# A change to a kernel

A Trainium2 kernel in Tile. Each change is traced through the code before it is run; then its result is given, and at the end why.

## The inputs

From the reference program:

~~~python
D_MODEL = 1024
BATCH = 1
SEQ = 1024
DEPTH = 2
N_A_LAYERS = (DEPTH + 1) // 2
N_B_LAYERS = DEPTH // 2
DEEPNORM_ALPHA = (2.0 * DEPTH) ** 0.25
DEEPNORM_BETA = (8.0 * DEPTH) ** -0.25
LN_EPS = 1e-5
RMS_EPS = 1e-5
GLA_HEADS = 4
GLA_DK_TOTAL = D_MODEL // 2
GLA_DV_TOTAL = D_MODEL
GLA_DK = GLA_DK_TOTAL // GLA_HEADS
GLA_DV = GLA_DV_TOTAL // GLA_HEADS
GLA_GATE_RANK = 16
GLA_GATE_TAU = 16.0
GLA_CHUNK = 64
GLA_IN = 2 * GLA_DK_TOTAL + 2 * GLA_DV_TOTAL + GLA_GATE_RANK
SWA_GROUPS = ((128, 1), (512, 4), (2048, 16))
SWA_N_GROUPS = len(SWA_GROUPS)
SWA_HEAD_DIM = 128
SWA_Q_HEADS = 8
SWA_KV_HEADS = 2
SWA_REP = SWA_Q_HEADS // SWA_KV_HEADS
SWA_OUT = SWA_Q_HEADS * SWA_HEAD_DIM
SWA_Q_TOTAL = SWA_N_GROUPS * SWA_OUT
SWA_IN = SWA_Q_TOTAL + SWA_OUT
SWA_KV_HALF = SWA_N_GROUPS * SWA_KV_HEADS * SWA_HEAD_DIM
SWA_KV_TOTAL = 2 * SWA_KV_HALF
SWA_BLOCK = 128
ROPE_THETA = 10000.0
N_MIXERS = 2
RMS_EPS_2 = 1e-6
Q_BLOCK = 128
MAX_POS_OFFSET = 4096
DA_HEADS = 8
def setup_inputs(seed=0):
    out = dict(first_inputs(seed))
    for name, value in second_inputs(seed + 1).items():
        if name != "x":
            out[name + "_2"] = value
    return out
def setup_inputs(seed=0):
    import zlib
    import numpy as np
    out = dict(_drawn_inputs(seed))
    spreads = {}
    factors = {'gla_w_a2': 2.706,
     'gla_b_a2': 6.492,
     'gla_norm_g': 8.0,
     'norm_g0_2': 6.451,
     'lam_q1_2': 7.681,
     'lam_k1_2': 5.957,
     'lam_q2_2': 5.891,
     'lam_k2_2': 8.0,
     'subln_g_2': 6.041,
     'ada_b1_2': 5.0,
     'norm_g1_2': 8.0,
     'q_a_norm_g_2': 8.0,
     'kv_a_norm_g_2': 8.0,
     'final_norm_g_2': 2.965}
    for name, (base, spread) in spreads.items():
        noise = np.random.default_rng([zlib.crc32(name.encode()), seed]).standard_normal(out[name].shape)
        drawn = base * np.exp(spread * noise) if base else spread * noise
        out[name] = __import__('jax').numpy.asarray(drawn.astype(out[name].dtype))
    for name, factor in factors.items():
        out[name] = (out[name] * factor).astype(out[name].dtype)
    return out
~~~

## The kernel

This version passes the check below. Parts that the changes do not touch are left out, as marked.

~~~python
import math
from collections import deque
from contextlib import ExitStack
import numpy as _np
import concourse.bass as bass
from concourse import mybir
F32 = mybir.dt.float32
F32R = mybir.dt.float32r
U8 = mybir.dt.uint8
I32 = mybir.dt.int32
AF = mybir.ActivationFunctionType
OP = mybir.AluOpType
AX = mybir.AxisListType.X
PSUM = bass.MemoryType.PSUM
# ... lines 15 to 28 left out
class Fill:
    def __init__(self):
        self.units, self.cur, self.tag, self.done, self.credit = deque(), deque(), None, set(), 0.0
    def add(self, *units):
        self.units.extend(units)
    def step(self):
        if not self.cur:
            if not self.units:
                return None
            u = self.units.popleft()
            u.prep()
            if self.units:
                self.units[0].prep()
            self.cur, self.tag = deque(u.pieces), u.tag
        f, cost = self.cur.popleft()
        f()
        if not self.cur:
            self.done.add(self.tag)
        return cost
    def give(self, ns):
        self.credit += ns
        while self.credit > 0:
            c = self.step()
            if c is None:
                self.credit = 0.0
                return
            self.credit -= c
    def need(self, tag):
        while tag not in self.done:
            if self.step() is None:
                raise KeyError(tag)
# ... lines 60 to 65 stand in the diff
    def prep(self):
        if self.w is None:
            self.w = self._prep()
class Kern:
    def __init__(self, tc, A, out, stop):
        self.tc, self.nc, self.A, self.out, self.stop = tc, tc.nc, A, out, stop
    def dram(self, name, shape):
        return self.nc.dram_tensor(name, shape, F32).ap()
    def lo(self, eng, out, src, hi):
        eng.tensor_tensor(out, src, hi.bitcast(F32), op=OP.subtract)
    def mm3(self, ps, l, r, first, last):
        mm = self.nc.tensor.matmul
        mm(ps, l[0], r[0], start=first, stop=False)
        mm(ps, l[0], r[1], start=False, stop=False)
        mm(ps, l[1], r[0], start=False, stop=last)
    def wunit(self, src, kts=8, mean=None):
        nc, wp = self.nc, self.wp
        raw = wp.tile([128, kts, 128], F32, name="wraw", bufs=2)
# ... lines 84 to 86 left out
        hi = wp.tile([128, kts, 128], F32R, name="whi", bufs=2)
        lo = wp.tile([128, kts, 128], F32R, name="wlo", bufs=2)
# ... lines 89 to 91 left out
    def wwide(self, pool, src, bufs, kt=8):
        nc = self.nc
        hi = pool.tile([128, kt, 256], F32R, name="wvhi", bufs=bufs)
        lo = pool.tile([128, kt, 256], F32R, name="wvlo", bufs=bufs)
        st = min(kt, 2)
# ... lines 97 to 102 left out
    def u_t(self, tag, wfn, evac, x=None, kts=8, halves=(0, 1)):
        u = Unit(tag, wfn)
        ps = {}
        def piece(hf, kt):
            xh, xl = x or (self.xh, self.xl)
# ... lines 108 to 114 stand in the diff
            for kt in range(kts):
                u.pieces.append((lambda hf=hf, kt=kt: piece(hf, kt), 650))
        return u
    def u_v(self, tag, wfn, evac, sts=range(8), x=None, kts=8, sel=None):
        u = Unit(tag, wfn)
        ps = {}
        def piece(st, k0):
            xh, xl = x or (self.xh, self.xl)
            if k0 == 0:
# ... lines 124 to 132 stand in the diff
        for st in sts:
            for k0 in range(0, kts, 2):
                u.pieces.append((lambda st=st, k0=k0: piece(st, k0), 655))
        return u
    def u_gate(self, h, src, pool):
        def evac(hf, s, ps):
            z = pool.tile([128, 512], F32, name="zt", bufs=2)
            (self.nc.vector.tensor_copy if hf else self.nc.scalar.copy)(z, ps)
            self.nc.sync.dma_start(self.zd[h, :, s], z)
        return self.u_t(("g", h), lambda: self.wunit(src), evac)
    def vec(self, name, j=0, n=1):
        o = VOFF[name][0] + j
        return self.vecs[:, o:o + n]
    def build(self):
        tc, nc, A = self.tc, self.nc, self.A
        with ExitStack() as ctx:
            self.cp = cp = ctx.enter_context(tc.tile_pool(name="const", bufs=1))
            self.xp = ctx.enter_context(tc.tile_pool(name="xt", bufs=1))
# ... lines 151 to 158 stand in the diff
            self.ones_r = cp.tile([128, 128], F32R, name="ones_r")
            self.cv = cp.tile([128, 4], F32, name="cv")
            self.mods = cp.tile([128, 2, 24], F32, name="mods")
# ... lines 162 to 189 left out
    def gla(self):
        tc, nc, A = self.tc, self.nc, self.A
        V, S, G, T = nc.vector, nc.scalar, nc.gpsimd, nc.tensor
        with ExitStack() as ctx:
# ... lines 194 to 196 left out
            gp = early.enter_context(tc.tile_pool(name="gla1", bufs=1))
# ... lines 198 to 200 left out
            wa = gp.tile([128, 8, 128], F32R, name="wa")
            V.memset(wa.bitcast(F32), 0.0)
            S.copy(wa[:, :, 0:16], war)
            self.lo(V, wa[:, :, 32:48], war, wa[:, :, 0:16])
            for hf in range(2):
                for kt in range(8):
# ... lines 207 to 214 stand in the diff
            nc.sync.dma_start(wa2[0:16, :], A["gla_wa2"])
# ... lines 216 to 219 left out
            for li in range(7):
                G.tensor_copy(masks[:, li * 256:li * 256 + 256].rearrange("p (c i) -> p c i", i=64),
                              mraw[:, li:li + 1, :].to_broadcast([128, 4, 64]))
            alr = g0.tile([64, 1024], F32, name="alr")
            for hf in range(2):
# ... lines 225 to 236 stand in the diff
                return self.u_t(("q", h), lambda: self.wunit(A["gla_wq"][h]), lambda hf, s, ps: V.tensor_scalar(
                    qT[h][:, s], ps, 128.0 ** -0.5, None, op0=OP.mult))
            def u_k(h):
                kT[h] = gp.tile([128, 1024], F32, name="kT", bufs=2)
                return self.u_t(("k", h), lambda: self.wunit(A["gla_wk"][h]), lambda hf, s, ps: S.copy(kT[h][:, s], ps))
            def u_vv(h):
                v[h] = gp.tile([128, 8, 256], F32, name="v")
                return self.u_v(("v", h), lambda: self.wwide(gp, A["gla_wv"][h], 1),
                                lambda st, ps: (S.copy if st % 2 else V.tensor_copy)(v[h][:, st, :], ps))
            def u_g(h):
                return self.u_gate(h, A["gla_wg"][h], gp)
            fill.add(u_q(0), u_k(0))
            for h in range(4):
# ... lines 250 to 261 stand in the diff
        V, S, G, T = nc.vector, nc.scalar, nc.gpsimd, nc.tensor
# ... lines 263 to 266 left out
        for hf in range(2):
# ... lines 268 to 272 left out
        S.activation(ab, ab, AF.Exp, scale=-1.0)
        S.activation(ab, ab, AF.Ln, bias=self.one)
        V.tensor_tensor(la, la, ab, op=OP.subtract)
# ... lines 276 to 280 left out
        for hf in range(2):
# ... lines 282 to 319 left out
        S.activation(e, e, AF.Exp, scale=tau)
        kh = gp.tile([128, 1024], F32, name="ktl", bufs=2)
        V.tensor_tensor(kh, kT, e, op=OP.mult)
        e = gp.tile([128, 1024], F32, name="e", bufs=2)
        S.activation(e, b, AF.Exp, scale=tau)
        qh = gp.tile([128, 1024], F32, name="la")
        G.tensor_tensor(qh, qT, e, op=OP.mult)
# ... lines 327 to 331 left out
        for hf in range(2):
            pt = pp.tile([128, 4, 128], F32, name="ms")
# ... lines 334 to 337 left out
        st = None
        for hf in range(2):
# ... lines 340 to 345 left out
                    pu = pp.tile([128, 256], F32, name="ms")
# ... lines 347 to 352 left out
                    nst = gp.tile([128, 256], F32, name="st", bufs=2)
# ... lines 354 to 359 left out
            pr = pp.tile([128, 512], F32, name="ms")
# ... lines 361 to 368 left out
            rs = gp.tile([128, 512], F32, name="rs")
            S.activation(rs, pr, AF.Ln, bias=self.eps5, scale=1.0 / 256.0)
            S.activation(rs, rs, AF.Exp, scale=-0.5)
            for d in range(2):
                y = gp.tile([128, 512], F32, name="y", bufs=2)
# ... lines 374 to 401 stand in the diff
                part = gp.tile([128, 2], F32, name="part")
                for hf in range(2):
                    raw = gp.tile([128, 512], F32, name="xa", bufs=2)
                    nc.sync.dma_start(raw, A[("gla_won", "swa_won")[i]][kt, :, half(hf)])
# ... lines 406 to 412 stand in the diff
        V.tensor_tensor(lp, lam[:, 0:4:2, :], lam[:, 1:4:2, :], op=OP.mult)
        ls = gp.tile([128, 2], F32, name="ls")
        V.tensor_reduce(ls, lp, AX, OP.add)
        S.activation(ls, ls, AF.Exp)
# ... lines 417 to 425 left out
        for hf in range(2):
            s = half(hf)
            pi_ = gp.tile([128, 512], I32, name="xb")
            nc.sync.dma_start(pi_, A["positions"][:, s].to_broadcast([128, 512]))
            ang = gp.tile([128, 512], F32, name="xc")
            V.tensor_copy(ang, pi_)
            V.tensor_scalar(ang, ang, inv[:, 0:1], None, op0=OP.mult)
            for f in range(2):
                k = gp.tile([128, 512], F32, name="xb")
                r = gp.tile([128, 512], F32, name="xa", bufs=2)
# ... lines 436 to 445 left out
                else:
                    V.tensor_scalar(r, r, lim, -lim, op0=OP.min, op1=OP.max)
# ... lines 448 to 453 stand in the diff
        ctx = ExitStack()
        bx = ctx.enter_context(tc.tile_pool(name=name, bufs=2, side="right", reuse_waits="tile"))
        pp = ctx.enter_context(tc.tile_pool(name=name + "ps", bufs=2, space=PSUM, side="right", reuse_waits="tile"))
        octx = ExitStack()
        bo = octx.enter_context(tc.tile_pool(name=name + "o", bufs=2, side="right", reuse_waits="tile"))
        mm2 = octx.enter_context(tc.tile_pool(name=name + "mm", bufs=2, space=PSUM, side="right", reuse_waits="tile"))
# ... lines 460 to 471 left out
            rs = bx.tile([128, 512], F32, name="rs")
# ... lines 473 to 475 left out
        def finish(hf, X, pst, last):
# ... lines 477 to 480 left out
            if ln is not None:
                if mod is not None:
                    pst = pp.tile([128, 512], F32, name="stat")
                for c in range(8):
                    x = X[c]
                    V.tensor_tensor(x, x, rs, op=OP.mult)
# ... lines 487 to 494 stand in the diff
                if mod is None:
                    return
                rs = rstd(pst, self.eps6)
            for c in range(8):
                t = bx.tile([128, 512], F32, name="t")
                V.tensor_tensor(t, X[c], rs, op=OP.mult)
                if mod is None:
                    V.tensor_scalar(t, t, self.vec("final_g", c), None, op0=OP.mult)
# ... lines 503 to 510 stand in the diff
        for hf in range(2):
            s = half(hf)
            oh, ol = [], []
            for kt in range(8):
# ... lines 515 to 524 left out
                oh.append(a)
                ol.append(b)
            mu = None
# ... lines 528 to 535 stand in the diff
            pst = pp.tile([128, 512], F32, name="stat")
# ... lines 537 to 567 left out
        class Rest:
            pass
# ... lines 570 to 582 stand in the diff
        tc, nc, A = self.tc, self.nc, self.A
        V, S, G, T = nc.vector, nc.scalar, nc.gpsimd, nc.tensor
        RES = (1, 4, 8)
        SWAP = ((0, 64, 64), (64, 0, 64))
        scale = 128.0 ** -0.5
        with ExitStack() as ctx:
            sp = ctx.enter_context(tc.tile_pool(name="swa", bufs=1, reuse_waits="tile"))
            band = sp.tile([128, 3, 128], F32, name="band")
            nc.sync.dma_start(band, A["swa_band"])
            sel = sp.tile([128, 4, 128], F32, name="sel")
# ... lines 593 to 623 left out
            pp = ctx.enter_context(tc.tile_pool(name="swps", bufs=2, space=PSUM, reuse_waits="tile"))
            K, Q, P, ST, OO = {}, {}, {}, {}, {}
            C = ap.tile([128, 1024], F32, name="C")
            Sn = ap.tile([128, 1024], F32, name="Sn")
            nc.sync.dma_start(C, A["swa_cos"])
            nc.sync.dma_start(Sn, A["swa_sin"])
            def u_rope(tag, store, src, name, g, bufs):
                def prep():
                    store[tag] = ap.tile([128, 1024], F32, name=name, bufs=bufs)
                    return self.wunit(src)
                def evac(hf, s, ps):
                    t1, t2 = self.rope(ap, ps, C, Sn, s, SWAP)
                    if g == 0:
                        V.tensor_tensor(store[tag][:, s], t1, t2, op=OP.add)
                    else:
                        r = RES[g]
                        n = 512 // r
                        d = store[tag].rearrange("p (r i) -> p i r", r=r)[:, n * hf:n * hf + n, :]
                        V.tensor_tensor(d, t1.rearrange("p (i r) -> p i r", r=r), t2.rearrange("p (i r) -> p i r", r=r),
                                        op=OP.add)
                return self.u_t(tag, prep, evac)
# ... lines 645 to 653 left out
            def stat(h, g, st, b):
# ... lines 655 to 657 left out
                if g == 1:
                    return st1[:, b // 2, st, b % 2:b % 2 + 1]
                return st2[:, b, st:st + 1]
            def scores(h, g):
                kv = h // 4
                fill.need(("q", h, g))
                if g == 0:
                    ST[h] = (ap.tile([128, 3, 2, 8], F32, name="N3"), ap.tile([128, 4, 2, 2], F32, name="st1"),
                             ap.tile([128, 8, 2], F32, name="st2"), ap.tile([128, 3, 8], F32, name="nm"))
                N3, st1, st2, nm = ST[h]
                lst, width = blocks[g]
                p = P[g] = ap.tile([128, width], F32, name=f"P{g}")
                q, k = Q[("q", h, g)], K[("k", kv, g)]
                for b2 in range(0, 8, 2):
                    sc = pp.tile([128, 2, 256], F32, name="sc")
# ... lines 673 to 713 left out
                D = ap.tile([128, 3, 8], F32, name="D")
# ... lines 715 to 743 left out
            def values(h, g, wts):
# ... lines 745 to 765 left out
                for b, prev, off, w_ in blocks[g][0]:
                    V.tensor_scalar(P[g][:, off:off + w_], P[g][:, off:off + w_], wts[g][:, b:b + 1], None, op0=OP.mult)
                    pt = pp.tile([128, 256], F32, name="pt", bufs=1)
                    for j in range(w_ // 128):
                        T.transpose(pt[:, j * 128:j * 128 + 128], P[g][:, off + j * 128:off + j * 128 + 128], self.ident)
                    PT = ap.tile([128, 256], F32, name="PT", bufs=3)
                    (V.tensor_copy if n % 2 else S.copy)(PT[:, :w_], pt[:, :w_])
                    n += 1
                    if prevs is not None:
                        flush()
                    prevs = (b, w_, PT)
                    fill.give(700)
                flush()
            fill = Fill()
            fill.add(*[u_rope(("k", 0, g), K, A["swa_wk"][g * 2], "K", g, 4) for g in range(3)])
            for h in range(8):
                for g in range(3):
                    fill.add(u_rope(("q", h, g), Q, A["swa_wq"][g * 8 + h], "q", g, 3))
                    if h == 3:
                        fill.add(u_rope(("k", 1, g), K, A["swa_wk"][g * 2 + 1], "K", g, 4))
                if h not in (0, 3):
                    fill.add(self.u_gate(h, A["swa_wg"][h], ap))
            fill.add(self.u_gate(0, A["swa_wg"][0], ap), self.u_gate(3, A["swa_wg"][3], ap))
            for g in range(3):
                scores(0, g)
            for h in range(8):
                wts = weights(h)
                for g in range(3):
                    values(h, g, wts)
                    if g == 2:
                        for hf in range(2):
                            s = half(hf)
                            y = ap.tile([128, 512], F32, name="y", bufs=2)
                            (V.tensor_copy if hf else S.copy)(y, OO[h][hf])
                            nc.sync.dma_start(self.od[h, :, s], y)
                    if h < 7:
                        scores(h + 1, g)
            fill.drain()
    def load_rope(self, p):
        C = p.tile([128, 1024], F32, name="C", bufs=1)
        Sn = p.tile([128, 1024], F32, name="Sn", bufs=1)
        self.nc.sync.dma_start(C, self.roped[0])
# ... lines 808 to 823 stand in the diff
        rows = (slice(0, 64), slice(64, 128))
        with ExitStack() as ctx:
            with tc.tile_pool(name="dav", bufs=1, reuse_waits="tile") as vp:
# ... lines 827 to 845 left out
            dp = ctx.enter_context(tc.tile_pool(name="da", bufs=1, reuse_waits="tile"))
            pp = ctx.enter_context(tc.tile_pool(name="daps", bufs=1, space=PSUM, reuse_waits="tile"))
# ... lines 848 to 850 left out
            QS, KH, KL, VH = {}, {}, {}, {}
            def u_q(h):
                def prep():
# ... lines 854 to 866 stand in the diff
                    KH[h] = [dp.tile([128, 1024], F32R, name=f"kh{c}", bufs=2) for c in range(2)]
                    KL[h] = dp.tile([128, 1024], F32R, name="kl", bufs=2)
                    return self.wunit(A["da_wk"][h])
                def evac(hf, s, ps):
                    t1, t2 = self.rope(dp, ps, C, Sn, s, self.SWAP64)
                    V.tensor_tensor(t1, t1, t2, op=OP.add)
                    for c in range(2):
                        a, b = rows[c], rows[1 - c]
                        S.copy(KH[h][c][a, s], t1[a])
                        V.tensor_copy(KH[h][c][b, s], t1[a])
                        self.lo(G, KL[h][a, s], t1[a], KH[h][c][a, s])
                return self.u_t(("k", h), prep, evac)
            def load_v(h):
                vr = dp.tile([128, 8, 128], F32, name="vr")
                nc.sync.dma_start(vr, self.vd[h // 2][:, :, (h % 2) * 128:(h % 2) * 128 + 128])
                vh = dp.tile([128, 8, 128], F32R, name="vh", bufs=2)
                vl = dp.tile([128, 8, 128], F32R, name="vl", bufs=2)
                S.copy(vh, vr)
                self.lo(G, vl, vr, vh)
                VH[h] = (vh, vl)
            fill = Fill()
            for h in range(8):
                fill.add(u_q(h), u_k(h))
                if h:
                    fill.add(self.u_gate(h - 1, A["da_wz"][h - 1], dp))
            fill.add(self.u_gate(7, A["da_wz"][7], dp))
            PT, PP, den = {}, {}, {}
            def pv(qb):
                h = qb // 4
                po = pp.tile([128, 512], F32, name="po")
                o, pr = po[:, 0:256], po[:, 256:512]
                vh, vl = VH[h]
                PTh, PTl = PT.pop(qb)
                for j in range(8):
                    self.mm3(o, (vh[:, j, :], vl[:, j, :]), (PTh[:, j, :], PTl[:, j, :]), j == 0, j == 7)
                sq = dp.tile([128, 256], F32, name="sq", bufs=2)
                S.activation(sq, o, AF.Square)
# ... lines 904 to 916 stand in the diff
                        fill.need(("k", h))
                        load_v(h)
                    q0 = t * 128
                    dn = dp.tile([128, 4], F32, name="den", bufs=2)
                    P = []
                    for c in range(2):
                        sc = pp.tile([128, 1024], F32, name="sc", bufs=2)
# ... lines 924 to 928 left out
                        p = dp.tile([128, 1024], F32, name="P", bufs=3)
                        S.activation(p, sc, AF.Exp, bias=dn[:, 2 + c:3 + c], accum_out=dn[:, c:c + 1])
                        P.append(p)
                    V.reciprocal(dn[:, 0:2], dn[:, 0:2])
                    V.tensor_tensor(dn[:, 1:2], dn[:, 1:2], self.nlam, op=OP.mult)
# ... lines 934 to 950 stand in the diff
        V, S, G, T = nc.vector, nc.scalar, nc.gpsimd, nc.tensor
        scale = 192.0 ** -0.5
        rows = (slice(0, 64), slice(64, 128))
        with ExitStack() as ctx:
            mp = ctx.enter_context(tc.tile_pool(name="mla", bufs=1, reuse_waits="tile"))
            ck = [mp.tile([128, 2, 1024], F32R, name=f"ck{i}") for i in range(2)]
            rot, qa, kp = [], [], []
            with tc.tile_pool(name="ml0", bufs=1, reuse_waits="tile") as p0:
# ... lines 959 to 961 left out
                    def prep():
                        if c not in w:
                            w[c] = self.wunit(A["mla_w"][first + c])
                        return w[c]
# ... lines 966 to 973 left out
                    ps = self.mmp.tile([128, 512], F32, name="mm")
# ... lines 975 to 991 left out
                    wr = self.wp.tile([128, 8, 128], F32, name="wraw", bufs=2)
                    nc.sync.dma_start(wr[:, :, 0:64], A["mla_wkp"])
                    nc.sync.dma_start(wr[:, :, 64:128], A["mla_wkp"])
                    wh = self.wp.tile([128, 8, 128], F32R, name="whi", bufs=2)
# ... lines 996 to 1019 left out
                mq = ctx.enter_context(tc.tile_pool(name="mlq", bufs=1, side="right", reuse_waits="tile"))
                rot += self.load_rope(mq)
                C, Sn = rot
                qa += [mq.tile([128, 3, 1024], F32R, name=f"qa{i}") for i in range(2)]
                kp += [mq.tile([128, 1024], F32R, name=f"kp{i}") for i in range(2)]
# ... lines 1025 to 1031 stand in the diff
                    S.copy(d[0][:, s], ps)
                    self.lo(V, d[1][:, s], ps, d[0][:, s])
                return evac
            def u_qp(pr):
                def prep():
                    QP[pr] = [ap.tile([128, 1024], F32R, name=f"qp{c}") for c in range(2)]
                    return self.wunit(A["mla_wqp"][pr], kts=3)
                def evac(hf, s, ps):
                    t1, t2 = self.rope(ap, ps, C, Sn, s, self.SWAP64)
                    V.tensor_tensor(t1, t1, t2, op=OP.add)
                    for c in range(2):
# ... lines 1043 to 1059 stand in the diff
                u._prep = prep
                return u
            fill = Fill()
            for h in range(8):
# ... lines 1064 to 1075 stand in the diff
                    self.mm3(o, (vh[:, j, vc], vl[:, j, vc]), (PTh[:, j, :], PTl[:, j, :]), j == 0, j == 7)
# ... lines 1077 to 1084 stand in the diff
                        fill.need(("qn", h))
                        if h % 2 == 0:
                            fill.need(("qp", h // 2))
                    c = h % 2
                    qp, qn, kn = QP[h // 2], QN[h], KN[h]
                    qsl = slice(t * 128, t * 128 + 128)
                    sc = pp.tile([128, 1024], F32, name="sc", bufs=2)
                    for hf in range(2):
                        s = half(hf)
                        T.matmul(sc[:, s], qp[c][:, qsl], kp[0][:, s], start=True, stop=False)
                        T.matmul(sc[:, s], qp[c][rows[c], qsl], kp[1][rows[c], s], start=False, stop=False)
                        self.mm3(sc[:, s], (qn[0][:, qsl], qn[1][:, qsl]), (kn[0][:, s], kn[1][:, s]), False, True)
# ... lines 1097 to 1119 stand in the diff
    return _np.ascontiguousarray(w.reshape(k // 128, 128, c // n, n).transpose(2, 1, 0, 3))
def _lay(i):
# ... lines 1122 to 1171 left out
    ms = []
# ... lines 1173 to 1195 left out
    A = {n: nc.dram_tensor("in_" + n, a.shape, mybir.dt.from_np(a.dtype), kind="ExternalInput").ap()
         for n, a in arrays.items()}
# ... lines 1198 to 1208 left out
~~~

## The check

Each version is built for the chip and then run in the instruction-level simulator with its race detector on. The run must end, and the outputs must be finite and agree with the reference within bounds. A version can fail by a data race, a semaphore race, a deadlock, NaN or inf, wrong values, a read of memory that it has not written, or a refusal by the build. The simulator fills memory that was never written with NaN and refuses most reads of bytes that still belong to an earlier tile. Tile gives a tile its slot at its first write; tiles of one tag take their slots in the order in which the code first writes them, while other ready work may be reordered; a deadlock over slots is found when the kernel is built. The race detector takes semaphore waits and drains, with what follows from them, as order. Queue order serves between TensorE's matmuls and transposes, except in the row-tile case below; on another engine it does not order a compute instruction's write after an earlier compute instruction's read, whatever the distance. It also counts as data races, when nothing orders them, two engines on one PSUM bank and 32-partition quadrant, reads included; two matmuls from different row tiles of one tiling mode into one bank and quadrant; and two Pool instructions in which different Q7 cores both read or both write the same 16 partitions, the cores being counted from each operand's start partition. A wait on an engine's compute instruction covers its earlier compute instructions. Most reads of SBUF or PSUM bytes last written under another tensor's name are refused, padding included.

## Change 1, to the kernel above

~~~diff
--- before.py
+++ after.py
@@ -60,6 +60,11 @@
     def drain(self):
         while self.step() is not None:
             pass
+class Parts:
+    def __init__(self, tiles, per):
+        self.tiles, self.per = tiles, per
+    def __call__(self, kt):
+        return self.tiles[kt // self.per][:, kt % self.per, :]
 class Unit:
     def __init__(self, tag, prep):
         self.tag, self._prep, self.w, self.pieces = tag, prep, None, []
@@ -108,7 +113,7 @@
             s = half(hf)
             if kt == 0:
                 ps[hf] = self.mmp.tile([128, 512], F32, name="mm")
-            self.mm3(ps[hf], (u.w[0][:, kt, :], u.w[1][:, kt, :]), (xh[:, kt, s], xl[:, kt, s]), kt == 0, kt == kts - 1)
+            self.mm3(ps[hf], (u.w[0][:, kt, :], u.w[1][:, kt, :]), (xh(kt)[:, s], xl(kt)[:, s]), kt == 0, kt == kts - 1)
             if kt == kts - 1:
                 evac(hf, s, ps[hf])
         for hf in halves:
@@ -124,9 +129,9 @@
                 ps[st] = self.mmp.tile([128, 256], F32, name="mm")
             for kt in (k0, k0 + 1):
                 if sel is None:
-                    pick = lambda t: t[:, kt, st * 128:st * 128 + 128]
+                    pick = lambda t: t(kt)[:, st * 128:st * 128 + 128]
                 else:
-                    pick = lambda t: sel(t[:, kt, :], st)
+                    pick = lambda t: sel(t(kt), st)
                 self.mm3(ps[st], (pick(xh), pick(xl)), (u.w[0][:, kt, :], u.w[1][:, kt, :]), kt == 0, kt == kts - 1)
             if k0 + 2 >= kts:
                 evac(st, ps[st])
@@ -151,8 +156,8 @@
             self.wp = ctx.enter_context(tc.tile_pool(name="w", bufs=2))
             self.mmp = ctx.enter_context(tc.tile_pool(name="mm", bufs=2, space=PSUM))
             ctx.enter_context(tc.manual_schedule(engines={mybir.EngineType.PE}))
-            self.xh = self.xp.tile([128, 8, 1024], F32R, name="xh")
-            self.xl = self.xp.tile([128, 8, 1024], F32R, name="xl")
+            self.xh, self.xl = (Parts([self.xp.tile([128, 4, 1024], F32R, name=f"{n}{i}") for i in range(2)], 4)
+                                for n in ("xh", "xl"))
             self.vecs = cp.tile([128, NVEC], F32, name="vecs")
             self.ident = cp.tile([128, 128], F32, name="ident")
             self.ones = cp.tile([128, 128], F32, name="ones")
@@ -207,8 +212,8 @@
                     s = half(hf)
                     raw = gp.tile([128, 512], F32, name="xraw", bufs=4)
                     nc.sync.dma_start(raw, A["xT"][kt, :, s])
-                    S.copy(self.xh[:, kt, s], raw)
-                    self.lo(V, self.xl[:, kt, s], raw, self.xh[:, kt, s])
+                    S.copy(self.xh(kt)[:, s], raw)
+                    self.lo(V, self.xl(kt)[:, s], raw, self.xh(kt)[:, s])
             nc.sync.dma_start(self.ident, A["ident"])
             wa2 = g0.tile([64, 512], F32, name="wa2")
             V.memset(wa2, 0.0)
@@ -225,12 +230,13 @@
                 s = half(hf)
                 ps = self.mmp.tile([128, 512], F32, name="mm")
                 for kt in range(8):
-                    T.matmul(ps, wa[:, kt, :], self.xh[:, kt, s], start=kt == 0, stop=False)
-                    T.matmul(ps, wa[:, kt, :], self.xl[:, kt, s], start=False, stop=kt == 7)
+                    T.matmul(ps, wa[:, kt, :], self.xh(kt)[:, s], start=kt == 0, stop=False)
+                    T.matmul(ps, wa[:, kt, :], self.xl(kt)[:, s], start=False, stop=kt == 7)
                 V.tensor_copy(alr[:, s], ps[:64])
             early.close()
             gp = ctx.enter_context(tc.tile_pool(name="gla", bufs=1, reuse_waits="tile"))
             fill = Fill()
+            self.sc = None
             qT, kT, v = {}, {}, {}
             def u_q(h):
                 qT[h] = gp.tile([128, 1024], F32, name="qT", bufs=2)
@@ -250,12 +256,14 @@
                 fill.need(("k", h))
                 fill.add(u_vv(h))
                 if h < 3:
-                    fill.add(u_q(h + 1), u_k(h + 1), u_g(h))
+                    ada = [self.u_ada(gp, pp, i // 6, i % 6) for i in range(4 * h, 4 * h + 4)]
+                    fill.add(ada[0], u_q(h + 1), ada[1], u_k(h + 1), ada[2], u_g(h), ada[3])
                 else:
                     fill.add(*[u_g(i) for i in range(3, 8)])
                 self.gla_core(gp, pp, fill, h, qT[h], kT[h], v[h], wa2, alr, masks)
-                if h < 3:
-                    self.extras(gp, pp, h)
+                if h == 2:
+                    fill.need(("ada", 1, 5))
+                    self.extras(gp)
             fill.drain()
     def gla_core(self, gp, pp, fill, h, qT, kT, v, wa2, alr, masks):
         nc = self.nc
@@ -374,28 +382,39 @@
                 V.scalar_tensor_tensor(y, o[d], self.vec("norm_g", 2 * h + d), rs, op0=OP.mult, op1=OP.mult)
                 nc.sync.dma_start(self.od[2 * h + d, :, s], y)
             fill.give(2500)
-    def extras(self, gp, pp, i):
+    def u_ada(self, gp, pp, i, t):
+        nc, A = self.nc, self.A
+        V, S, T = nc.vector, nc.scalar, nc.tensor
+        acc = {}
+        def prep():
+            if self.sc is None:
+                self.sc = gp.tile([128, 8], F32, name="sc")
+                S.activation(self.sc, self.vec("c", 0, 8), AF.Silu)
+            acc[0] = gp.tile([128, 512], F32, name="xb")
+            for kt in range(8):
+                raw = gp.tile([128, 512], F32, name="xa", bufs=2)
+                nc.sync.dma_start(raw, A[f"ada_w{i}"][kt, :, t * 512:t * 512 + 512])
+                if kt == 0:
+                    V.tensor_scalar(acc[0], raw, self.sc[:, 0:1], None, op0=OP.mult)
+                else:
+                    V.scalar_tensor_tensor(acc[0], raw, self.sc[:, kt:kt + 1], acc[0], op0=OP.mult, op1=OP.add)
+            return acc[0]
+        def piece():
+            pm = pp.tile([128, 512], F32, name="ms")
+            T.matmul(pm, self.ones, acc[0], start=True, stop=True)
+            d = gp.tile([128, 4, 128], F32, name="xc")
+            V.tensor_tensor(d, pm.rearrange("p (j n) -> p j n", n=128),
+                            self.ident[:, None, :].to_broadcast([128, 4, 128]), op=OP.mult)
+            col = gp.tile([128, 4], F32, name="col")
+            V.tensor_reduce(col, d, AX, OP.add)
+            V.tensor_tensor(self.mods[:, i, t * 4:t * 4 + 4], col, self.vec(f"ada_b{i}", t * 4, 4), op=OP.add)
+        u = Unit(("ada", i, t), prep)
+        u.pieces.append((piece, 858))
+        return u
+    def extras(self, gp):
         nc, A = self.nc, self.A
         V, S, G, T = nc.vector, nc.scalar, nc.gpsimd, nc.tensor
-        if i < 2:
-            sc = gp.tile([128, 8], F32, name="sc")
-            S.activation(sc, self.vec("c", 0, 8), AF.Silu)
-            for t in range(6):
-                acc = gp.tile([128, 512], F32, name="xb")
-                for kt in range(8):
-                    raw = gp.tile([128, 512], F32, name="xa", bufs=2)
-                    nc.sync.dma_start(raw, A[f"ada_w{i}"][kt, :, t * 512:t * 512 + 512])
-                    if kt == 0:
-                        V.tensor_scalar(acc, raw, sc[:, 0:1], None, op0=OP.mult)
-                    else:
-                        V.scalar_tensor_tensor(acc, raw, sc[:, kt:kt + 1], acc, op0=OP.mult, op1=OP.add)
-                pm = pp.tile([128, 512], F32, name="ms")
-                T.matmul(pm, self.ones, acc, start=True, stop=True)
-                V.tensor_tensor(acc.rearrange("p (j n) -> p j n", n=128), pm.rearrange("p (j n) -> p j n", n=128),
-                                self.ident[:, None, :].to_broadcast([128, 4, 128]), op=OP.mult)
-                col = gp.tile([128, 4], F32, name="col")
-                V.tensor_reduce(col, acc.rearrange("p (j n) -> p j n", n=128), AX, OP.add)
-                V.tensor_tensor(self.mods[:, i, t * 4:t * 4 + 4], col, self.vec(f"ada_b{i}", t * 4, 4), op=OP.add)
+        for i in range(2):
             V.scalar_tensor_tensor(self.gsc[:, i, :], self.mods[:, i, 8:16], 1.0, self.vec(f"norm_g{i}", 0, 8),
                                    op0=OP.add, op1=OP.mult)
             for kt in range(8):
@@ -406,7 +425,6 @@
                     V.tensor_reduce(part[:, hf:hf + 1], raw, AX, OP.add)
                 V.tensor_tensor(self.wbar[:, i, kt:kt + 1], part[:, 0:1], part[:, 1:2], op=OP.add)
             V.tensor_scalar(self.wbar[:, i, :], self.wbar[:, i, :], 1.0 / 1024.0, None, op0=OP.mult)
-            return
         lam = gp.tile([128, 4, 64], F32, name="xb")
         nc.sync.dma_start(lam, A["lam"].to_broadcast([128, 4, 64]))
         lp = gp.tile([128, 2, 64], F32, name="xc")
@@ -448,6 +466,17 @@
                     S.activation(r, r, AF.Sin)
                     V.tensor_scalar(r, r, inv[:, 1:2], None, op0=OP.mult)
                 nc.sync.dma_start(self.roped[f][:, s], r)
+    def rsqrt(self, pool, x, n):
+        G = self.nc.gpsimd
+        y = pool.tile([128, n], F32, name="ry")
+        t = pool.tile([128, n], F32, name="rt")
+        G.tensor_scalar(y.bitcast(I32), x.bitcast(I32), -0.5, 1597463007.0, op0=OP.mult, op1=OP.add)
+        for _ in range(3):
+            G.tensor_tensor(t, y, y, op=OP.mult)
+            G.tensor_tensor(t, t, x, op=OP.mult)
+            G.tensor_scalar(t, t, -0.5, 1.5, op0=OP.mult, op1=OP.add)
+            G.tensor_tensor(y, y, t, op=OP.mult)
+        return y
     def boundary(self, name, wo, res, res_out, ln=None, gate=None, mod=None):
         tc, nc = self.tc, self.nc
         V, S, G, T = nc.vector, nc.scalar, nc.gpsimd, nc.tensor
@@ -487,8 +516,8 @@
                     V.tensor_scalar(x, x, self.vec(f"ln_g{ln}", c), self.vec(f"ln_b{ln}", c), op0=OP.mult, op1=OP.add)
                     nc.sync.dma_start(res_out[c, :, s], x)
                     if mod is None:
-                        S.copy(self.xh[:, c, s], x)
-                        self.lo(G, self.xl[:, c, s], x, self.xh[:, c, s])
+                        S.copy(self.xh(c)[:, s], x)
+                        self.lo(G, self.xl(c)[:, s], x, self.xh(c)[:, s])
                     else:
                         add_stat(pst, split_sq(x), c)
                         yield
@@ -503,8 +532,8 @@
                     nc.sync.dma_start(self.out[c, :, s], t)
                     continue
                 V.tensor_scalar(t, t, self.gsc[:, mod, c:c + 1], self.mods[:, mod, c:c + 1], op0=OP.mult, op1=OP.add)
-                S.copy(self.xh[:, c, s], t)
-                self.lo(G if c % 2 else V, self.xl[:, c, s], t, self.xh[:, c, s])
+                S.copy(self.xh(c)[:, s], t)
+                self.lo(G if c % 2 else V, self.xl(c)[:, s], t, self.xh(c)[:, s])
         tail = iter(())
         mean = self.wbar[:, ln, :] if ln is not None else None
         units = [Unit(None, lambda c=c: self.wunit(wo[c], mean=mean)) for _ in range(2) for c in range(8)]
@@ -528,8 +557,8 @@
             if ln is not None:
                 pm = pp.tile([128, 512], F32, name="stat")
                 for c in range(8):
-                    T.matmul(pm, self.ones_r, self.xh[:, c, s], start=c == 0, stop=False)
-                    T.matmul(pm, self.ones_r, self.xl[:, c, s], start=False, stop=c == 7)
+                    T.matmul(pm, self.ones_r, self.xh(c)[:, s], start=c == 0, stop=False)
+                    T.matmul(pm, self.ones_r, self.xl(c)[:, s], start=False, stop=c == 7)
                 mu = bo.tile([128, 512], F32, name="mu", bufs=1)
                 S.activation(mu, pm, AF.Copy, scale=1.0 / 1024.0)
             X = []
@@ -570,13 +599,19 @@
         r = Rest()
         r.tail, r.close = tail, ctx.close
         return r
-    def rope(self, rp, ps, C, Sn, s, swap):
+    def rope(self, rp, ps, C, Sn, s, swap, scale=None):
         nc = self.nc
         sw = rp.tile([128, 512], F32, name="sw", bufs=1)
         for a, b, n in swap:
-            nc.scalar.copy(sw[a:a + n], ps[b:b + n])
+            if scale is None:
+                nc.scalar.copy(sw[a:a + n], ps[b:b + n])
+            else:
+                nc.scalar.activation(sw[a:a + n], ps[b:b + n], AF.Copy, scale=scale)
         t1 = rp.tile([128, 512], F32, name="t1", bufs=1)
-        nc.vector.tensor_tensor(t1, ps, C[:, s], op=OP.mult)
+        if scale is None:
+            nc.vector.tensor_tensor(t1, ps, C[:, s], op=OP.mult)
+        else:
+            nc.vector.scalar_tensor_tensor(t1, ps, scale, C[:, s], op0=OP.mult, op1=OP.mult)
         nc.gpsimd.tensor_tensor(sw, sw, Sn[:, s], op=OP.mult)
         return t1, sw
     def swa(self, before):
@@ -808,16 +843,14 @@
         self.nc.sync.dma_start(Sn, self.roped[1])
         return C, Sn
     SWAP64 = ((0, 32, 32), (32, 0, 32), (64, 96, 32), (96, 64, 32))
-    def attend(self, pp, P, PTh, PTl, qo, gap):
+    def attend(self, pp, P, PTh, PTl, qo, j):
         nc = self.nc
-        for j in range(2):
-            pt = pp.tile([128, 4, 128], F32, name="pt", bufs=1)
-            for i in range(4):
-                nc.tensor.transpose(pt[:, i, :], P[:, (4 * j + i) * 128:(4 * j + i) * 128 + 128], self.ident)
-            hi = PTh[:, 4 * j:4 * j + 4, qo:qo + 128]
-            nc.scalar.copy(hi, pt)
-            self.lo(nc.vector, PTl[:, 4 * j:4 * j + 4, qo:qo + 128], pt, hi)
-            gap()
+        pt = pp.tile([128, 4, 128], F32, name="pt", bufs=1)
+        for i in range(4):
+            nc.tensor.transpose(pt[:, i, :], P[:, (4 * j + i) * 128:(4 * j + i) * 128 + 128], self.ident)
+        hi = PTh[:, 4 * j:4 * j + 4, qo:qo + 128]
+        nc.scalar.copy(hi, pt)
+        self.lo(nc.vector, PTl[:, 4 * j:4 * j + 4, qo:qo + 128], pt, hi)
     def da(self, before):
         tc, nc, A = self.tc, self.nc, self.A
         V, S, G, T = nc.vector, nc.scalar, nc.gpsimd, nc.tensor
@@ -854,13 +887,12 @@
                     QS[h] = [dp.tile([128, 1024], F32R, name=f"qs{c}", bufs=2) for c in range(2)]
                     return self.wunit(A["da_wq"][h])
                 def evac(hf, s, ps):
-                    t1, t2 = self.rope(dp, ps, C, Sn, s, self.SWAP64)
+                    t1, t2 = self.rope(dp, ps, C, Sn, s, self.SWAP64, scale=0.125)
                     V.tensor_tensor(t1, t1, t2, op=OP.add)
                     for c in range(2):
                         a, b = rows[c], rows[1 - c]
-                        S.activation(QS[h][c][a, s], t1[a], AF.Copy, scale=0.125)
-                        V.scalar_tensor_tensor(QS[h][c][b, s], t1[a], 0.125, QS[h][c][a, s].bitcast(F32), op0=OP.mult,
-                                               op1=OP.subtract)
+                        S.copy(QS[h][c][a, s], t1[a])
+                        self.lo(G, QS[h][c][b, s], t1[a], QS[h][c][a, s])
                 return self.u_t(("q", h), prep, evac)
             def u_k(h):
                 def prep():
@@ -904,13 +936,13 @@
                 return h, qb % 4, o, pr, sq
             def norm(h, qb, o, pr, sq):
                 T.matmul(pr, self.ones, sq, start=True, stop=True)
-                rs = dp.tile([128, 256], F32, name="rs", bufs=1)
-                S.activation(rs, pr, AF.Ln, bias=self.eps6, scale=1.0 / 128.0)
-                S.activation(rs, rs, AF.Exp, scale=-0.5)
+                ms = dp.tile([128, 256], F32, name="ms")
+                S.activation(ms, pr, AF.Identity, bias=self.eps6, scale=1.0 / 128.0)
+                rs = self.rsqrt(dp, ms, 256)
                 y = dp.tile([128, 256], F32, name="y", bufs=2)
                 V.scalar_tensor_tensor(y, o, sub, rs, op0=OP.mult, op1=OP.mult)
                 nc.sync.dma_start(self.od[h, :, qb * 256:qb * 256 + 256], y)
-            for i in range(64 + 3):
+            for i in range(64 + 1):
                 if i < 64:
                     h, t = divmod(i, 8)
                     if t == 0:
@@ -934,17 +966,20 @@
                     V.tensor_scalar(P[1], P[1], dn[:, 1:2], None, op0=OP.mult)
                     V.scalar_tensor_tensor(P[0], P[0], dn[:, 0:1], P[1], op0=OP.mult, op1=OP.add)
                     PP[i] = P[0]
-                fill.give(900)
-                nrm = None
-                if i >= 3 and i % 2 == 1:
-                    nrm = pv((i - 3) // 2)
                 j = i - 1
                 if 0 <= j < 64:
                     if j % 2 == 0:
                         PT[j // 2] = (dp.tile([128, 8, 256], F32R, name="PTh"), dp.tile([128, 8, 256], F32R, name="PTl"))
-                    self.attend(pp, PP.pop(j), *PT[j // 2], (j % 2) * 128, lambda: fill.give(1400))
-                if nrm is not None:
-                    norm(*nrm)
+                    p = PP.pop(j)
+                    self.attend(pp, p, *PT[j // 2], (j % 2) * 128, 0)
+                    fill.give(2200)
+                    self.attend(pp, p, *PT[j // 2], (j % 2) * 128, 1)
+                    fill.give(1100)
+                    if j % 2:
+                        fill.give(500)
+                        nrm = pv(j // 2)
+                        fill.give(700)
+                        norm(*nrm)
             fill.drain()
     def mla(self, before):
         tc, nc, A = self.tc, self.nc, self.A
@@ -1025,7 +1060,9 @@
                 pre.drain()
             ap = ctx.enter_context(tc.tile_pool(name="mlat", bufs=1, reuse_waits="tile"))
             pp = ctx.enter_context(tc.tile_pool(name="mlps", bufs=1, space=PSUM, reuse_waits="tile"))
-            big = [self.xp.tile([128, 4, 8, 256], F32R, name=n) for n in ("xh", "xl")]
+            pt_ = self.xp.tile([128, 2, 8, 256], F32R, name="xh0")
+            p_ = self.xp.tile([128, 4, 1024], F32, name="xh1")
+            v_ = [self.xp.tile([128, 2, 8, 256], F32R, name=f"xl{i}") for i in range(2)]
             QP, QN, KN, VH = {}, {}, {}, {}
             def split_to(d):
                 def evac(hf, s, ps):
@@ -1043,17 +1080,17 @@
                         a, b = rows[c], rows[1 - c]
                         S.copy(QP[pr][c][a, s], t1[a])
                         V.tensor_tensor(QP[pr][c][b, s], t1[a], QP[pr][c][a, s].bitcast(F32), op=OP.subtract)
-                return self.u_t(("qp", pr), prep, evac, x=qa, kts=3)
+                return self.u_t(("qp", pr), prep, evac, x=(Parts(qa[:1], 3), Parts(qa[1:], 3)), kts=3)
             def u_vv(pr):
                 def prep():
-                    VH[pr] = (big[1][:, 2 * (pr % 2)], big[1][:, 2 * (pr % 2) + 1])
+                    VH[pr] = (v_[pr % 2][:, 0], v_[pr % 2][:, 1])
                     return self.wwide(ap, A["mla_wv"][pr], 1, kt=2)
                 def evac(st, ps):
                     S.copy(VH[pr][0][:, st, :], ps)
                     self.lo(V, VH[pr][1][:, st, :], ps, VH[pr][0][:, st, :])
-                return self.u_v(("v", pr), prep, evac, x=ck, kts=2)
+                return self.u_v(("v", pr), prep, evac, x=[Parts([t], 2) for t in ck], kts=2)
             def u_n(tag, h, D, src, x, kts):
-                u = self.u_t((tag, h), None, lambda hf, s, ps: split_to(D[h])(hf, s, ps), x=x, kts=kts)
+                u = self.u_t((tag, h), None, lambda hf, s, ps: split_to(D[h])(hf, s, ps), x=[Parts([t], kts) for t in x], kts=kts)
                 def prep():
                     D[h] = [ap.tile([128, 1024], F32R, name=f"{tag}{i}", bufs=2) for i in range(2)]
                     return self.wunit(src, kts=kts)
@@ -1064,12 +1101,12 @@
                 fill.add(u_n("kn", h, KN, A["mla_wkn"][h], ck, 2), u_n("qn", h, QN, A["mla_wqn"][h], qa, 3))
                 if h % 2 == 0:
                     fill.add(u_qp(h // 2), u_vv(h // 2))
-            PT, PP = {}, {}
+            PP = {}
             def pv(qb):
                 h = qb // 4
                 c = h % 2
                 vh, vl = VH[h // 2]
-                PTh, PTl = PT.pop(qb)
+                PTh, PTl = pt_[:, 0], pt_[:, 1]
                 o = pp.tile([128, 256], F32, name="po")
                 vc = slice(c * 128, c * 128 + 128)
                 for j in range(8):
@@ -1077,8 +1114,7 @@
                 y = ap.tile([128, 256], F32, name="y")
                 S.copy(y, o)
                 nc.sync.dma_start(self.od[h, :, (qb % 4) * 256:(qb % 4) * 256 + 256], y)
-            rate = 0.30
-            for i in range(64 + 3):
+            for i in range(64 + 2):
                 if i < 64:
                     h, t = divmod(i, 8)
                     if t == 0:
@@ -1097,23 +1133,22 @@
                     dn = ap.tile([128, 3], F32, name="den", bufs=2)
                     V.tensor_reduce(dn[:, 0:1], sc, AX, OP.max)
                     V.tensor_scalar(dn[:, 1:2], dn[:, 0:1], -scale, None, op0=OP.mult)
-                    P = ap.tile([128, 1024], F32, name="P", bufs=2)
+                    P = p_[:, i % 4, :]
                     S.activation(P, sc, AF.Exp, bias=dn[:, 1:2], scale=scale, accum_out=dn[:, 2:3])
                     V.reciprocal(dn[:, 2:3], dn[:, 2:3])
                     V.tensor_scalar(P, P, dn[:, 2:3], None, op0=OP.mult)
                     PP[i] = P
-                    fill.give(2160 * rate)
-                if i >= 3 and i % 2 == 1:
-                    qb = (i - 3) // 2
-                    if qb % 8 == 0:
-                        fill.need(("v", qb // 8))
-                    pv(qb)
-                    fill.give(2700 * rate)
-                j = i - 1
+                j = i - 2
                 if 0 <= j < 64:
-                    if j % 2 == 0:
-                        PT[j // 2] = (big[0][:, j // 2 % 2 * 2], big[0][:, j // 2 % 2 * 2 + 1])
-                    self.attend(pp, PP.pop(j), *PT[j // 2], (j % 2) * 128, lambda: fill.give(435 * rate))
+                    p = PP.pop(j)
+                    self.attend(pp, p, pt_[:, 0], pt_[:, 1], (j % 2) * 128, 0)
+                    fill.give(1300)
+                    self.attend(pp, p, pt_[:, 0], pt_[:, 1], (j % 2) * 128, 1)
+                    if j % 2:
+                        fill.give(1300)
+                        if j % 16 == 1:
+                            fill.need(("v", j // 16))
+                        pv(j // 2)
             fill.drain()
 def _chunks(w, n=128):
     k, c = w.shape
~~~

### Trace

1. Hunks in order.
- `Parts`: index helper, `tiles[kt // per][:, kt % per, :]`.
- `u_t`, `u_v`: operands become `xh(kt)`, `t(kt)`.
- `build`: `xh`/`xl` become four tiles `xh0`, `xh1`, `xl0`, `xl1`.
- `gla`: x loads use `Parts`; `self.sc = None`; ada units interleaved; `extras` only at h == 2.
- `u_ada`: tags `xb`, `xa`, `xc`, `col`, `sc`, PSUM `ms`.
- `extras`: loops i over 2.
- `rsqrt`: Pool, tags `ry`, `rt`.
- `boundary`: `Parts` indexing.
- `rope`: optional `scale`.
- `attend`: one half per call.
- `da`: q scale in rope, low part on Pool, `norm` with `rsqrt`, loop to 65, new gives.
- `mla`: `pt_`, `p_`, `v_` in the x slots, `Parts` operands, loop to 66, new gives.

2. `Parts` arithmetic. x: per 4, kt 0 gives tile 0 row 0, kt 3 row 3, kt 4 tile 1 row 0, kt 7 row 3. `Parts(qa[:1], 3)`: kt 0..2 in tile 0. `ck`: per 2, kts 2. `u_n` now builds `Parts` eagerly; `qa += [...]` has run by then. In `u_v`, `pick` is called in the same iteration that defines it. Other uses in left-out lines are not visible.

3. Ada units. Is `xb` (bufs=1) overwritten early? `step` preps only one unit ahead, and the order is `ada[0], q, ada[1], k, ada[2], g, ada[3]`, then the next `u_vv`; no two ada units are adjacent, so ada 1's prep runs when q is popped, after ada 0's only piece. `i // 6, i % 6` for 0..11 covers both sets; `fill.need(("ada", 1, 5))` precedes `extras`, so `mods` is written before `gsc` reads it. Whether an `ms` tile is live across a give inside `gla_core` lies in left-out lines.

4. `rsqrt`. Int bits times -0.5 plus 1597463007 is the usual seed; fp32 rounding moves it by little. Three steps of y(1.5 - 0.5xy²) converge. `ms`, `ry`, `rt` are SBUF, so Pool may read them; PSUM `pr` is read by ScalarE only.

5. `da` low part on Pool. c = 0 reads t1[0:64] and `QS[h][0][0:64]`, writes partitions 64:128; c = 1 the reverse, in another tile. Counted from the start partition, cores 0-3 read t1's halves in both the q and the k units. The low part equals t1 - hi with t1 already scaled by 0.125, as before.

6. `da` pacing. Per two tiles: 3300 + 3300 + 500 + 700 = 7800, so 31200 per head; units q, k, gate cost 3 × 16 × 650 = 31200 per head. The q2 unit's first evac piece starts after 20800 + 10400 + 4550 = 35750 credits, given at i = 10; `QS[0]` was last read at i = 7. The next head shifts both sides by the same amount, so the two-slot tags hold.

7. `mla` buffers. `P = p_[:, i % 4, :]` is read at i + 2: four slots suffice. `pt_` is one buffer, but `pv(j // 2)` comes before the next even j rewrites it, and Tile tracks that tile. Nothing lost.

8. `mla` pacing. Does the fill now run ahead of its two-slot tags `kn0`, `kn1`? Gives per two j: 1300 (even) + 1300 + 1300 (odd) = 3900, or 31200 per two heads. Unit costs: kn 4 × 650 = 2600, qn 3900, qp 3900, vv 8 × 655 = 5240; two heads cost 22140. The old rate gave about 1314 per tile, 21024 per two heads, just below the cost. The new one exceeds it, so the lead grows.

9. Hand run. i = 0: `need` forces kn0, qn0, qp0 without credit. Costs are then counted from vv0: vv0 to 5240, kn1 7840, qn1 11740, kn2 14340, qn2 18240, qp1 22140, vv1 27380, kn3 29980, qn3 33880, kn4 36480, qn4 40380. At j = 1 (i = 3) credit has paid six vv0 pieces; `need(("v", 0))` forces two more (1310). Credit position is therefore cost minus 1310. At i = 8, 11700 has been given against 10430 for qn1, so nothing is forced; later needs are also met.

10. First trips of `kn`. kn2's first evac piece starts at cost 12390, credit 11080: reached at i = 7, after that trip's scores, the last read of KN[0]. kn3's starts at 28030, credit 26720: given at i = 15, after the last read of KN[1]. Both just hold.

11. kn4. Its second piece starts at 34530, credit 33220; its fourth at 35830, credit 34520. Given: 31200 after j = 15 (i = 17), 32500 at i = 18, 33800 then 35100 at i = 19. So both halves of kn4 and both evacs are issued at i = 19. The evac is `S.copy(d[0][:, s], ps)` into KN[4], `name=f"{tag}{i}", bufs=2`. The slots hold KN[2] and KN[3]; KN[2] is read by the scores of i = 16..23 and KN[3] by 24..31. So KN[4]'s first write needs the scores of i = 23.

12. Could PE reach i = 23? At i = 20 the give brings 36400; qn4's first piece (credit 35170) runs: `ps[hf] = self.mmp.tile(...)`, `mmp` with `bufs=2`. Both `mm` slots hold kn4's halves, whose only readers are the evac copies and the `lo` that follows each, all writing KN[4]. So the qn4 matmul waits for the kn4 evac. `tc.manual_schedule(engines={mybir.EngineType.PE})` keeps PE in code order, so the scores of i = 21..23 stand behind that matmul. The cycle: qn4 matmul, `mm` slot, kn4 evac, KN[2] release, scores at i = 23, qn4 matmul. Reordering on other engines cannot break it.

13. Could qp1 (tag `qp{c}`, bufs=1) block sooner? Its evac is issued at i = 11, before QP[0]'s last read at i = 15. There rope frees the first half's PSUM, one `mm` slot stays usable, and a free-pool allocator gets by; less certain than step 12. If it did stick, the class is the same.

14. Weighing: the indexing, ada, rsqrt and DA changes appear to hold. The MLA fill outruns the two-slot K tiles and closes a slot cycle on every schedule, which the build meets before any value is computed. The forecast is a deadlock over slots.

Verdict before the run: it deadlocks (chance of passing: 6 in 100).

### Result

The version deadlocked.

~~~text
DeadlockException: Deadlock detected!
Tile wvhi_22851 (needed by I-22855, InstTensorCopy from kernel.py::105) is waiting for a slot of tag 'wvhi' (without tag= or offset=, a tile's tag is its name) of pool 'mlat' (bufs=1); all of that tag's slots are held by wvhi_22115.
Tile kn0_21786 (needed by I-21923, InstTensorCopy from kernel.py::1069) is waiting for a slot of tag 'kn0' (without tag= or offset=, a tile's tag is its name) of pool 'mlat' (bufs=2); all of that tag's slots are held by kn0_21005, kn0_21500.
Tile whi_22261 (needed by I-22263, InstTensorCopy from kernel.py::94) is waiting for a slot of tag 'whi' (without tag= or offset=, a tile's tag is its name) of pool 'w' (bufs=2); all of that tag's slots are held by whi_21912, whi_21997.
Tile wraw_22545 (needed by I-22546, InstDMACopy from kernel.py::89) is waiting for a slot of tag 'wraw' (without tag= or offset=, a tile's tag is its name) of pool 'w' (bufs=2); all of that tag's slots are held by wraw_22259, wraw_22460.
Tile mm_22001 (needed by I-22002, InstMatmult from kernel.py::83) is waiting for a slot of tag 'mm' (without tag= or offset=, a tile's tag is its name) of pool 'mm' (bufs=2); all of that tag's slots are held by mm_21916, mm_21932.
If the tiles on a line above must be live at the same time, raise bufs= for their tag or give some of them another tag.
  line 1241, in kernel: _program(nc, arrays)
  line 1234, in _program: with TileContext(nc) as tc:
~~~

## Trying a fix

Steps 11 and 12 found this: mm_22001 waits on two held mm slots, kn0_21786 on kn0_21005 and kn0_21500; the weight tiles queue behind. Repair must cap the lead at one head, whatever the give; step 13's single-buffered qp{c} needs two slots for that lead.

~~~diff
--- before.py
+++ after.py
@@ -1072,5 +1072,5 @@
             def u_qp(pr):
                 def prep():
-                    QP[pr] = [ap.tile([128, 1024], F32R, name=f"qp{c}") for c in range(2)]
+                    QP[pr] = [ap.tile([128, 1024], F32R, name=f"qp{c}", bufs=2) for c in range(2)]
                     return self.wunit(A["mla_wqp"][pr], kts=3)
                 def evac(hf, s, ps):
@@ -1098,8 +1098,9 @@
                 return u
             fill = Fill()
-            for h in range(8):
+            def feed(h):
                 fill.add(u_n("kn", h, KN, A["mla_wkn"][h], ck, 2), u_n("qn", h, QN, A["mla_wqn"][h], qa, 3))
                 if h % 2 == 0:
                     fill.add(u_qp(h // 2), u_vv(h // 2))
+            feed(0)
             PP = {}
             def pv(qb):
@@ -1122,4 +1123,6 @@
                         if h % 2 == 0:
                             fill.need(("qp", h // 2))
+                        if h < 7:
+                            feed(h + 1)
                     c = h % 2
                     qp, qn, kn = QP[h // 2], QN[h], KN[h]
~~~

Head h+1 is queued only after the scores of head h-1 are issued, so the kn, qn and qp slots it takes wait on earlier code alone, and VH's other half is free by then. The second qp pair costs 8 KiB per partition, which the removed two-slot P tag gave back. Remaining risks are left-out allocations and a value or race fault that the deadlock hid, since no run has reached the simulator. Chance of passing: 83 in 100.

The patched version passed the check.

The run confirms that the patched version builds and passes the check; it was not run on a chip. The patch cures the fault for the check and keeps the new gives. It gives up the lead beyond the next head: an even head queues 6500 of units against 15600 of gives, so `step` can find the queue empty, and the next unit's early `prep` is lost there. "needs two slots" is not proven: no run tested the cap with `qp{c}` left at one slot. "must cap" is too strict as well: the kernel before the change queued all the units at once and held the lead down by its gives.

## Why change 1 failed

The deciding rule comes from the code and the message: a tile whose slot is freed only by later PE work must not block earlier PE work, since `manual_schedule` keeps PE in code order. Before the change `rate = 0.30` paid 21024 per two heads, below the unit cost of 22140, so the fill did not run ahead of the K tiles.

On a chip. The build stops while the instructions are being ordered, so no program exists and nothing reaches a chip.

The trace in hindsight. The forecast was right, by the reported cause. Steps 8 to 12 decided it, and their costs and credits stand when recounted. The message does not name the head, so KN[4] stays likely. Step 13 rested on a guess about the allocator; no `qp` tile is listed, and the patched version gives that tag two slots, so the patched version's run does not test the guess. The `ms` lifetime that step 3 left open and the values in steps 4 and 5 were in the patched version, which passed as a whole.

To carry over. When a change raises the rate at which filler work is issued in a fixed PE order, sum credit against unit cost and find the first unit whose evac needs a slot still read by later PE work. Then check whether PSUM slots let PE pass it.
